# Transformer block with differential attention, convolution branch and grouped mixture of experts

A Trainium2 kernel in raw Bass, and a series of changes to it. Each change is traced through the code, then its result is given.

The kernel normalises the input, projects it through weight chunks in a ring of three slots, and runs differential attention over 16 steps beside a gated convolution branch. VectorE and TensorE then route each token to two experts and pack the tokens into blocks of 64 rows, with a block count in `count_i` and an expert number per block in `small_i`. After `routed` rises to 1, the engines run a loop of `nblk` trips: the sync engine loads expert weights into `moe_w`, TensorE multiplies, ScalarE copies the result into `y_sb`, and GpSimd scatters it to `y_dram` by the row numbers in `idx`. The sync engine then loads the expert rows back into `dense`, which is a view of `moe_w`, for the final normalisation. All order between engines comes from hand-placed semaphores, with per-trip counts such as `y_ready` at `b + 1` and `y_out` at `16 * b`.

## The inputs

The reference program's inputs, by name, type and shape:

~~~text
x: float32 [1, 512, 1024]
w_in: float32 [1, 1024, 4608]
lambda_q1: float32 [1, 64]
lambda_k1: float32 [1, 64]
lambda_q2: float32 [1, 64]
lambda_k2: float32 [1, 64]
g_subln: float32 [1, 128]
rel_bias: float32 [32, 4]
w_attn_up: float32 [1, 512, 1024]
w_dw: float32 [1, 31, 512]
b_dw: float32 [1, 512]
g_conv_ln: float32 [1, 512]
b_conv_ln: float32 [1, 512]
w_conv_pw2: float32 [1, 512, 1024]
b_conv_pw2: float32 [1, 1024]
w_out: float32 [1, 1024, 1024]
g_mix: float32 [1, 1024]
g_ffn: float32 [1, 1024]
w_router_group: float32 [1, 1024, 8]
b_router_group: float32 [1, 8]
w_router_expert: float32 [1, 1024, 64]
b_router_expert: float32 [1, 64]
w_exp_gate: float32 [1, 64, 1024, 512]
w_exp_up: float32 [1, 64, 1024, 512]
w_exp_down: float32 [1, 64, 512, 1024]
g_final: float32 [1024]
~~~

## The kernel

This version passes the check below. Parts that the changes do not touch are left out, as marked.

~~~python
import math
from contextlib import ExitStack
import numpy as np
import concourse.bass as bass
from concourse import mybir
F32 = mybir.dt.float32
I32 = mybir.dt.int32
U32 = mybir.dt.uint32
ALU = mybir.AluOpType
ACT = mybir.ActivationFunctionType
X = mybir.AxisListType.X
P = 128
SEQ, D = 512, 1024
T = SEQ // P
KD = D // P
CHUNK = 64
HEADS, HD, VD = 4, 64, 128
CW = 512
KC = CW // P
TAPS = 31
BUCKETS, MAX_DIST = 32, 128
GROUPS, EPG = 8, 8
NE = GROUPS * EPG
DE = 512
BLK = 64
MAXB = 80
NW = 512
EPS = 1e-6
LAM_INIT = 0.8 - 0.6 * math.exp(0.0)
NEG = -3.0e38
FAR = 1.0e6
NBANK = 3
VEC_ROWS = [("g_mix", KD), ("b_pw2", KD), ("b_dw", KC), ("g_ln", KC), ("b_ln", KC), ("g_sub", 1)]
VEC, NVEC = {}, 0
# ... lines 35 to 37 left out
CONST = {}
# ... lines 39 to 43 left out
NCONST = _at
def constants():
    c = np.zeros((P, NCONST), np.float32)
    def put(name, value):
        a, w = CONST[name]
        value = np.asarray(value, np.float32)
        c[:value.shape[0], a:a + w] = value
# ... lines 51 to 55 left out
    put("pos", np.tile(np.arange(BLK), (P, 1)))
    put("block", np.tile(np.arange(MAXB + 1), (P, 1)))
    put("lane8", np.tile(np.arange(EPG), (P, 1)))
# ... lines 59 to 91 left out
PLAN = plan()
AT = {key: n for n, key in enumerate(PLAN)}
CHUNKS = ["glu_b", "glu_a", "q", "k", "v", "g0", "g1", "g2", "g3", "pw2", "up", "o0", "o1"]
LAST_TILE = {"glu_b": ("glu_b", 3), "glu_a": ("glu_a", 3), "q": ("q", 3), "k": ("k", 3), "v": ("v", 3),
             "g0": ("gate", 3), "g1": ("gate", 7), "g2": ("gate", 11), "g3": ("gate", 15),
             "pw2": ("yc", KD - 1), "up": ("ya", KD - 1), "o0": ("out", 6), "o1": ("out", 7)}
NRING = 3
def block_kernel(nc, a, out):
    def ap(name):
        return a[name]
    y_dram = nc.dram_tensor("expert_rows", [4 * SEQ, D // 2], F32, kind="Internal").ap()
    bias_dram = nc.dram_tensor("bias_rows", [HEADS, 5 * P], F32, kind="Internal").ap()
    with ExitStack() as ctx:
        def sb(name, shape, dt=F32):
            return ctx.enter_context(nc.sbuf_tensor("sb_" + name, shape, dt))
        def ps(name, shape):
            return ctx.enter_context(nc.psum_tensor("ps_" + name, shape, F32))
        def sem(name):
            return ctx.enter_context(nc.semaphore(name))
        consts = sb("consts", [P, NCONST])
        x = sb("x", [P, T, D])
        hT = sb("hT", [P, KD, SEQ])
        ring = sb("ring", [P, NRING, KD, NW])
        moe_w = sb("moe_w", [P, 6, 4, DE])
        v_sb = sb("v_sb", [P, T, CW])
        scratch = sb("scratch", [P, 4096])
        pad = sb("pad", [P, KC, SEQ + TAPS - 1])
        conv = sb("conv", [P, KC, SEQ])
        strip = sb("strip", [P, HEADS, SEQ])
        g_ffn = sb("g_ffn", [P, D])
        small = sb("small", [P, 512])
        rows29 = sb("rows29", [NVEC, P])
        taps_row = sb("taps_row", [TAPS, CW])
        rb_sb = sb("rb_sb", [BUCKETS, HEADS])
        lam_in = sb("lam_in", [P, 4, HD])
        w_r = sb("w_r", [P, KD, GROUPS + NE])
        b_r = sb("b_r", [P, GROUPS + NE])
        vec = sb("vec", [P, NVEC])
        taps = sb("taps", [P, KC, TAPS])
        def const(name, rows=P):
            at, w = CONST[name]
            return consts[0:rows, at:at + w]
        ident = const("ident")
        dense = moe_w[:, :, :, :].rearrange("p a b c -> p (a b c)")
        gates = dense[:, 0:16 * SEQ].rearrange("p (m s) -> p m s", s=SEQ)
# ... lines 137 to 155 left out
        def h2T(t):
            return dense[:, t * D:(t + 1) * D].rearrange("p (c s) -> p c s", s=P)
        spare = [[v_sb[:, :, :].rearrange("p t n -> p (t n)"), 0], [conv[:, :, :].rearrange("p t n -> p (t n)"), 0],
                 [strip[:, :, :].rearrange("p t n -> p (t n)"), 0]]
        def temp(*shape, rows=P):
            n = math.prod(shape)
            place = next(s for s in spare if s[1] + n <= 2048)
            view = place[0][0:rows, place[1]:place[1] + n]
            place[1] += n
            if len(shape) == 2:
                view = view.rearrange("p (a b) -> p a b", b=shape[1])
            if len(shape) == 3:
                view = view.rearrange("p (a b c) -> p a b c", b=shape[1], c=shape[2])
            if len(shape) == 4:
                view = view.rearrange("p (a b c d) -> p a b c d", b=shape[1], c=shape[2], d=shape[3])
            return view
        at_row, ge = temp(2 * T, P), temp(2 * T, MAXB + 1)
        in_block, at_pos = temp(2 * T, MAXB), temp(2 * T, BLK)
        hot_e, hot_sum = temp(2, T, NE), temp(T, NE)
        logits, sel, rank = temp(T, GROUPS + NE), temp(T, GROUPS, EPG), temp(T, NE)
        g_e, hot_g, hot_1, hot_2, le = (temp(T, EPG) for _ in range(5))
        gbest, code, m1, m2, d_e, gden, eden = (temp(T) for _ in range(7))
        eblk_b, table_m = temp(P, rows=NE), temp(MAXB, rows=NE)
        ecount, eblk, eend, ecmp = temp(1, rows=NE), temp(1, rows=NE), temp(1, rows=NE), temp(SEQ // BLK, rows=NE)
        first_slot, dest64, dblk, dpos = temp(NE), temp(2 * T), temp(2 * T), temp(2 * T)
        bank = [ps(f"proj{i}", [P, 512]) for i in range(NBANK)]
        ps_s = ps("scores", [P, 2, 512])
        ps_t = ps("aT", [P, 512])
        ps_o = ps("o", [P, 512])
        ps_oT = ps("oT", [P, P])
        ps_gu, ps_rows, ps_hTb = bank
        ps_actT = ps_t
        ps_y, ps_slots = ps_s[:, 0, :], ps_s[:, 1, :]
        in_const, in_small, in_bcast = sem("in_const"), sem("in_small"), sem("in_bcast")
        in_x = [sem(f"in_x{t}") for t in range(T)]
        in_ring = [sem(f"in_ring{i}") for i in range(NRING)]
        in_router = sem("in_router")
        bias_out, in_strip = sem("bias_out"), sem("in_strip")
        tile_done = sem("tile_done")
        bank_out = [sem(f"bank_out{i}") for i in range(NBANK)]
        link_v = sem("link_v")
        link_s = sem("link_s")
        x_sq, x_rms, xn_ready = sem("x_sq"), sem("x_rms"), sem("xn_ready")
        tick_set = sem("tick_set")
        eps_set, conv_step, var_step = sem("eps_set"), sem("conv_step"), sem("var_step")
        vec_ready = sem("vec_ready")
        rb_done, rb_ready = sem("rb_done"), sem("rb_ready")
        lam_sum, lam_exp = sem("lam_sum"), sem("lam_exp")
        pad_zero = sem("pad_zero")
        scores_done = sem("scores_done")
        max_ready, exp_ready = sem("max_ready"), sem("exp_ready")
        a_ready, aT_done, aT_ready = sem("a_ready"), sem("aT_done"), sem("aT_ready")
        o_done, o_sq, o_rms = sem("o_done"), sem("o_sq"), sem("o_rms")
        on_ready, oT_done, oT_ready = sem("on_ready"), sem("oT_done"), sem("oT_ready")
        xc_ready, sq_ready = sem("xc_ready"), sem("sq_ready")
        ln_std, ln_ready, u_ready = sem("ln_std"), sem("ln_ready"), sem("u_ready")
        gate_ready, merged = sem("gate_ready"), sem("merged")
        x2_sq, x2_rms = sem("x2_sq"), sem("x2_rms")
        h2_ready = sem("h2_ready")
        logits_done, g_exp_in, g_exp = sem("logits_done"), sem("g_exp_in"), sem("g_exp")
        e_exp_in, e_exp = sem("e_exp_in"), sem("e_exp")
        hot_ready, count_done = sem("hot_ready"), sem("count_done")
        nblk_ready, start_done = sem("nblk_ready"), sem("start_done")
        table_in, table_done, slots_in, slots_done = sem("table_in"), sem("table_done"), sem("slots_in"), sem("slots_done")
        in_w = [sem(f"in_w{i}") for i in range(6)]
        gu_used, down_used = sem("gu_used"), sem("down_used")
        hot_b, rows_done, rows_ready = sem("hot_b"), sem("rows_done"), sem("rows_ready")
        hTb_done, hTb_ready = sem("hTb_done"), sem("hTb_ready")
        sig_b_ready, act_ready = sem("sig_b_ready"), sem("act_ready")
        actT_done, actT_ready = sem("actT_done"), sem("actT_ready")
        y_ready, idx_ready, y_out = sem("y_ready"), sem("idx_ready"), sem("y_out")
        routed = sem("routed")
        loop_v = sem("loop_v")
        in_gfin, in_y = sem("in_gfin"), [sem(f"in_y{t}") for t in range(T)]
        z_ready, z_sq, z_rms, fin_ready, out_done = sem("z_ready"), sem("z_sq"), sem("z_rms"), sem("fin_ready"), sem("out_done")
        col = [0]
        def cols(n):
            col[0] += n
            assert col[0] <= 512
            return small[:, col[0] - n:col[0]]
        ssq, rms, rstd = cols(T), cols(T), cols(T)
        lam_dot, lam_e, neg_lam, gsub = cols(2), cols(2), cols(1), cols(1)
        nmax, esum, erec = cols(4), cols(4), cols(4)
        osq, orms, orstd = cols(2), cols(2), cols(2)
        ssq2, rms2, rstd2 = cols(T), cols(T), cols(T)
        ssq3, rms3, rstd3 = cols(T), cols(T), cols(T)
        wts = cols(2 * T)
        dest = cols(2 * T)
        small_i = sb("small_i", [P, MAXB], I32)
        count_i = sb("count_i", [1, 1], I32)
        slots = sb("slots", [P, MAXB])
        idx = sb("idx", [P, 2], U32)
        tick = sb("tick", [1, 2])
        onorm = sb("onorm", [P, 2, P])
        sq2 = sb("sq2", [P, 2, SEQ])
        ln = sb("ln", [P, SEQ])
        eps_col = small[:, 511:512]
        w_in = ap("w_in")[0].rearrange("(c p) n -> p c n", p=P)
        OQ, OK, OV, OG = 0, 512, 1024, 1536
        chunk_src = {
            "glu_b": w_in[:, :, OG + CW:OG + 2 * CW], "glu_a": w_in[:, :, OG:OG + CW],
            "q": w_in[:, :, OQ:OQ + NW], "k": w_in[:, :, OK:OK + NW], "v": w_in[:, :, OV:OV + NW],
        }
        for j in range(4):
            at = OG + 2 * CW + j * NW
            chunk_src[f"g{j}"] = w_in[:, :, at:at + NW]
        w_out = ap("w_out")[0].rearrange("(c p) n -> p c n", p=P)
        chunk_src["o0"], chunk_src["o1"] = w_out[:, :, 0:NW], w_out[:, :, NW:D]
        def chunk(name):
            i = CHUNKS.index(name) % NRING
            if name in ("up", "pw2"):
                return ring[:, i, :, :].rearrange("p (c h) n -> p c (h n)", c=KC)
            return ring[:, i, :, :]
        def chunk_ready(eng, name):
            n = CHUNKS.index(name)
            eng.wait_ge(in_ring[n % NRING], 16 * (n // NRING + 1))
        def tile_ready(eng, kind, m):
            eng.wait_ge(tile_done, AT[kind, m] + 1)
        def copied(kind, m):
            return bank_out[AT[kind, m] % NBANK]
        def tile_out(eng, kind, m):
            eng.wait_ge(copied(kind, m), AT[kind, m] // NBANK + 1)
        def bank_of(kind, m):
            return bank[AT[kind, m] % NBANK]
        STEPS = HEADS * T
        block = ctx.enter_context(nc.Block())
        @block.sync
        def _(sp):
            for t in range(T):
                sp.dma_start(x[:, t, :], ap("x")[0, t * P:(t + 1) * P, :]).then_inc(in_x[t], 16)
            for n, name in enumerate(CHUNKS):
                if n >= NRING:
                    tile_ready(sp, *LAST_TILE[CHUNKS[n - NRING]])
                if name in ("up", "pw2"):
                    src = ap("w_attn_up" if name == "up" else "w_conv_pw2")[0].rearrange("(c p) n -> p c n", p=P)
                    sp.dma_start(chunk(name), src).then_inc(in_ring[n % NRING], 16)
                else:
                    sp.dma_start(chunk(name), chunk_src[name]).then_inc(in_ring[n % NRING], 16)
                if name == "q":
                    sp.dma_start(g_ffn[:, :], ap("g_ffn")[0].partition_broadcast(P)).then_inc(in_router, 16)
                    sp.dma_start(b_r[:, 0:GROUPS], ap("b_router_group")[0].partition_broadcast(P)).then_inc(in_router, 16)
                    sp.dma_start(b_r[:, GROUPS:], ap("b_router_expert")[0].partition_broadcast(P)).then_inc(in_router, 16)
                    sp.dma_start(w_r[:, :, 0:GROUPS],
                                 ap("w_router_group")[0].rearrange("(p c) n -> p c n", c=KD)).then_inc(in_router, 16)
                    sp.dma_start(w_r[:, :, GROUPS:],
                                 ap("w_router_expert")[0].rearrange("(p c) n -> p c n", c=KD)).then_inc(in_router, 16)
            sp.wait_ge(routed, 1)
            sp.dma_start(g_fin[:, :], ap("g_final").partition_broadcast(P)).then_inc(in_gfin, 16)
            nblk = sp.value_load(count_i[0:1, 0:1], min_val=1, max_val=MAXB)
            wg = ap("w_exp_gate")[0].rearrange("e (p h c) f -> e h p c f", h=2, c=4)
            wu = ap("w_exp_up")[0].rearrange("e (p h c) f -> e h p c f", h=2, c=4)
            wd = ap("w_exp_down")[0].rearrange("e (h j p) n -> e h p j n", h=2, p=P)
            with sp.Fori(0, nblk) as b:
                e = sp.value_load(small_i[0:1, bass.ds(b, 1)], min_val=0, max_val=NE - 1)
                for half in range(2):
                    sp.wait_ge(routed, 1)
                    sp.wait_ge(gu_used, 2 * b)
                    for i, w in ((2 * half, wg), (2 * half + 1, wu)):
                        sp.dma_start(moe_w[:, i, :, :],
                                     w[bass.ds(e, 1), half].rearrange("e p c f -> (e p) c f")).then_inc(in_w[i], 16)
                for half in range(2):
                    sp.wait_ge(routed, 1)
                    sp.wait_ge(down_used, b)
                    sp.dma_start(moe_w[:, 4 + half, :, :].rearrange("p (j q) n -> p j (q n)", j=2),
                                 wd[bass.ds(e, 1), half].rearrange("e p j n -> (e p) j n")).then_inc(in_w[4 + half], 16)
            sp.wait_ge(y_out, 16 * nblk)
            for t in range(T):
                dst = dense[:, t * 2048:(t + 1) * 2048]
                sp.dma_start(dst, y_dram[4 * t * P:4 * (t + 1) * P, :].rearrange("(p r) n -> p (r n)", r=4))\
                    .then_inc(in_y[t], 16)
            for t in range(T):
                sp.wait_ge(fin_ready, t + 1)
                sp.dma_start(out[0, t * P:(t + 1) * P, :], x[:, t, :]).then_inc(out_done, 16)
            sp.wait_ge(out_done, 16 * T)
        @block.gpsimd
        def _(pool):
            pool.memset(pad[:, :, 0:TAPS - 1], 0.0).then_inc(pad_zero, 1)
            pool.memset(tick[:, :], 0.0).then_inc(tick_set, 1)
            pool.wait_ge(tick_set, 1)
            pool.wait_ge(rb_ready, 2)
            pool.dma_start(bias_dram, scratch[0:HEADS, 0:5 * P]).then_inc(bias_out, 16)
            pool.wait_ge(bias_out, 16)
            for h in range(HEADS):
                row = bias_dram[h, 0:SEQ]
                pool.dma_start(strip[:, h, :], bass.AP(tensor=row.tensor, offset=row.offset, ap=[[1, P], [1, SEQ]]))\
                    .then_inc(in_strip, 16)
            pool.wait_ge(routed, 1)
            nblk = pool.value_load(count_i[0:1, 0:1], min_val=1, max_val=MAXB)
            with pool.Fori(0, nblk) as b:
                pool.wait_ge(y_ready, b + 1)
                pool.wait_ge(tick_set, b + 1)
                pool.tensor_tensor(tick[:, 1:2], tick[:, 0:1], tick[:, 0:1], ALU.mult).then_inc(tick_set, 1)
                pool.indirect_dma_start(
                    out=y_dram, out_offset=bass.IndirectOffsetOnAxis(ap=idx[:, 0:1], axis=0),
                    in_=y_sb[:, 0, :], in_offset=None, bounds_check=4 * SEQ - 1, oob_is_err=False).then_inc(y_out, 16)
        @block.scalar
        def _(act_e):
            n_link = [0]
            def link(ins):
                n_link[0] += 1
                ins.then_inc(link_s, 1)
                act_e.wait_ge(link_s, n_link[0])
            act_e.dma_start(consts[:, :], ap("consts")).then_inc(in_const, 16)
            at = 0
            for name, rows in VEC_ROWS:
                src = {"g_mix": "g_mix", "b_pw2": "b_conv_pw2", "b_dw": "b_dw", "g_ln": "g_conv_ln",
                       "b_ln": "b_conv_ln", "g_sub": "g_subln"}[name]
# ... lines 363 to 369 left out
            for t in range(T):
                act_e.wait_ge(in_x[t], 16)
                act_e.activation(xn[:, t, :], x[:, t, :], ACT.Square, scale=D ** -0.5,
                                 accum_out=ssq[:, t:t + 1]).then_inc(x_sq, 1)
            act_e.wait_ge(x_sq, T)
# ... lines 375 to 399 left out
            def exps(s):
                act_e.wait_ge(max_ready, s + 1)
                n = P * (s % T + 1)
                for m in range(2):
                    j = 2 * (s % 2) + m
                    act_e.activation(s_sb[:, s % 2, m, 0:n], s_sb[:, s % 2, m, 0:n], ACT.Exp,
                                     bias=nmax[:, j:j + 1], accum_out=esum[:, j:j + 1]).then_inc(exp_ready, 1)
            def copy_aT(s):
                act_e.wait_ge(aT_done, s + 1)
                if s >= 2:
                    act_e.wait_ge(o_done, s - 1)
                n = P * (s % T + 1)
                act_e.activation(aT[:, s % 2, 0:n], ps_t[:, 0:n], ACT.Copy).then_inc(aT_ready, 1)
            def square_o(s):
                act_e.wait_ge(o_done, s + 1)
                if s >= 2:
                    act_e.wait_ge(oT_done, s - 1)
                    act_e.wait_ge(o_rms, s - 1)
                link(act_e.activation(onorm[:, s % 2, :], ps_o[:, 0:P], ACT.Square,
                                      scale=VD ** -0.5, accum_out=osq[:, s % 2:s % 2 + 1]))
                act_e.activation(orms[:, s % 2:s % 2 + 1], osq[:, s % 2:s % 2 + 1], ACT.Sqrt,
                                 bias=eps_col).then_inc(o_sq, 1)
            for s in range(STEPS + 2):
                if 1 <= s <= STEPS:
                    copy_aT(s - 1)
                if s < STEPS:
                    exps(s)
                    tile_ready(act_e, "gate", s)
                    act_e.activation(gates[:, s, :], bank_of("gate", s)[:, :], ACT.Copy).then_inc(copied("gate", s), 1)
                if s == 7:
                    for c in range(KC):
                        act_e.wait_ge(xc_ready, c + 1)
                        if c >= 2:
                            act_e.wait_ge(var_step, c - 1)
                        act_e.activation(sq2[:, c % 2, :], conv[:, c, :], ACT.Square, scale=CW ** -0.5)\
                            .then_inc(sq_ready, 1)
                if s == 9:
# ... lines 437 to 450 left out
            for t in range(T):
                tile_out(act_e, "out", 2 * t)
                tile_out(act_e, "out", 2 * t + 1)
                act_e.activation(h2[:, t, :], x[:, t, :], ACT.Square, scale=D ** -0.5,
                                 accum_out=ssq2[:, t:t + 1]).then_inc(x2_sq, 1)
                act_e.wait_ge(x2_sq, t + 1)
# ... lines 457 to 460 left out
                                 ACT.Copy).then_inc(copied("hT", 2 * t + 1), 1)
            act_e.wait_ge(g_exp_in, 1)
            act_e.activation(g_e, g_e, ACT.Exp).then_inc(g_exp, 1)
            act_e.wait_ge(e_exp_in, 1)
            act_e.activation(d_e, d_e, ACT.Exp).then_inc(e_exp, 1)
            act_e.wait_ge(routed, 1)
            nblk = act_e.value_load(count_i[0:1, 0:1], min_val=1, max_val=MAXB)
            with act_e.Fori(0, nblk) as b:
                act_e.wait_ge(gu_used, 2 * b + 2)
                act_e.activation(sig, ps_gu[:, 0:256], ACT.Sigmoid).then_inc(sig_b_ready, 1)
                act_e.wait_ge(actT_done, b + 1)
                act_e.activation(actT, ps_actT[:, 0:256].rearrange("p (c s) -> p c s", s=P), ACT.Copy)\
                    .then_inc(actT_ready, 1)
                act_e.wait_ge(down_used, b + 1)
                act_e.wait_ge(y_out, 16 * b)
                act_e.wait_ge(idx_ready, b + 1)
                act_e.activation(y_sb[:, 0, :], ps_y, ACT.Copy).then_inc(y_ready, 1)
            for t in range(T):
                act_e.wait_ge(z_ready, t + 1)
                act_e.activation(h2[:, t, :], x[:, t, :], ACT.Square, scale=D ** -0.5,
                                 accum_out=ssq3[:, t:t + 1]).then_inc(z_sq, 1)
                act_e.wait_ge(z_sq, t + 1)
                act_e.activation(rms3[:, t:t + 1], ssq3[:, t:t + 1], ACT.Sqrt, bias=eps_col).then_inc(z_rms, 1)
        @block.vector
        def _(dve):
            n_link = [0]
            def link(ins):
                n_link[0] += 1
                ins.then_inc(link_v, 1)
                dve.wait_ge(link_v, n_link[0])
            dve.memset(small[:, 511:512], EPS).then_inc(eps_set, 1)
            tile_ready(dve, "vec", 0)
            link(dve.tensor_copy(vec[:, :], bank_of("vec", 0)[:, 0:NVEC]))
            dve.tensor_scalar(gsub, vec[:, VEC["g_sub"]:VEC["g_sub"] + 1], 1.0 - LAM_INIT, None, ALU.mult)\
                .then_inc(vec_ready, 1)
            dve.tensor_copy(taps[:, :, :], bank_of("vec", 0)[:, P:P + KC * 32].rearrange("p (c k) -> p c k", k=32)[:, :, 0:TAPS])\
# ... lines 497 to 499 left out
            for t in range(T):
                dve.tensor_scalar(xn[:, t, :], x[:, t, :], rstd[:, t:t + 1], None, ALU.mult).then_inc(xn_ready, 1)
            dve.wait_ge(in_bcast, 64)
            for j in range(2):
# ... lines 504 to 506 left out
            for c in range(1, KD, 2):
                tile_ready(dve, "xT", c)
                dve.tensor_scalar(hT[:, c, :], bank_of("xT", c)[:, :], vec[:, VEC["g_mix"] + c:VEC["g_mix"] + c + 1],
                                  None, ALU.mult).then_inc(copied("xT", c), 1)
            for h in range(HEADS):
                tile_ready(dve, "strip", h)
                dst = bank_of("strip", h)
                link(dve.tensor_copy(strip[:, h, 0:3 * P], dst[:, 0:3 * P]))
                dve.tensor_tensor(strip[:, h, 3 * P:4 * P], dst[:, 3 * P:4 * P], const("mask"), ALU.add)\
                    .then_inc(copied("strip", h), 1)
            dve.wait_ge(pad_zero, 1)
# ... lines 518 to 523 left out
            link(dve.tensor_tensor(neg_lam, lam_e[:, 1:2], lam_e[:, 0:1], ALU.subtract))
            link(dve.tensor_scalar(neg_lam, neg_lam, -LAM_INIT, None, ALU.add))
            for m in range(KC):
                tile_out(dve, "glu_a", m)
# ... lines 528 to 539 left out
            def add_bias(s):
                h, i = s // T, s % T
                n = P * (i + 1)
                dve.wait_ge(scores_done, s + 1)
                if s >= 2:
                    dve.wait_ge(a_ready, s - 1)
                link(dve.tensor_tensor(
                    s_sb[:, s % 2, :, 0:n], ps_s[:, :, 0:n],
                    strip[:, h, SEQ - n:SEQ].unsqueeze(1).to_broadcast([P, 2, n]), ALU.add))
                dve.tensor_reduce(nmax[:, 2 * (s % 2):2 * (s % 2) + 2], s_sb[:, s % 2, :, 0:n], X, ALU.max, negate=True)\
                    .then_inc(max_ready, 1)
            def combine(s):
                n = P * (s % T + 1)
                j = 2 * (s % 2)
                dve.wait_ge(exp_ready, 2 * s + 2)
                link(dve.reciprocal(erec[:, j:j + 2], esum[:, j:j + 2]))
                link(dve.tensor_tensor(erec[:, j + 1:j + 2], erec[:, j + 1:j + 2], neg_lam, ALU.mult))
                link(dve.tensor_scalar(s_sb[:, s % 2, 1, 0:n], s_sb[:, s % 2, 1, 0:n], erec[:, j + 1:j + 2], None, ALU.mult))
                if s >= 2:
                    dve.wait_ge(aT_done, s - 1)
                dve.scalar_tensor_tensor(out=a_sb[:, s % 2, 0:n], in0=s_sb[:, s % 2, 0, 0:n], scalar=erec[:, j:j + 1],
                                         in1=s_sb[:, s % 2, 1, 0:n], op0=ALU.mult, op1=ALU.add).then_inc(a_ready, 1)
            def norm_o(s):
                b = s % 2
                dve.wait_ge(o_sq, s + 1)
                link(dve.reciprocal(orstd[:, b:b + 1], orms[:, b:b + 1]))
                if s >= 2:
                    dve.wait_ge(oT_done, s - 1)
                dve.tensor_scalar(onorm[:, b, :], ps_o[:, 0:P], orstd[:, b:b + 1], None, ALU.mult)\
                    .then_inc(o_rms, 1)
            def copy_oT(s):
                h, i = s // T, s % T
                dve.wait_ge(oT_done, s + 1)
                dve.tensor_scalar(oT[:, h, i * P:(i + 1) * P], ps_oT[:, :], gsub, None, ALU.mult)\
                    .then_inc(oT_ready, 1)
# ... lines 575 to 625 left out
            NR = GROUPS + NE
# ... lines 627 to 629 left out
            def over(v, n):
                return v.unsqueeze(2).to_broadcast([P, v.shape[1], n])
            def first_max(values, best, code, hot):
                link(dve.tensor_reduce(best, values, X, ALU.max))
                link(dve.tensor_tensor(hot, values, over(best, EPG), ALU.is_equal))
                link(dve.tensor_scalar(hot, hot, -float(EPG), None, ALU.mult))
                link(dve.tensor_tensor(hot, hot, lane8, ALU.add))
                link(dve.tensor_reduce(code, hot, X, ALU.min))
                link(dve.tensor_tensor(hot, hot, over(code, EPG), ALU.is_equal))
            lane8 = const("lane8").unsqueeze(1).to_broadcast([P, T, EPG])
            first_max(logits[:, :, 0:GROUPS], gbest, code, hot_g)
            dve.tensor_tensor(g_e, logits[:, :, 0:GROUPS], over(gbest, EPG), ALU.subtract).then_inc(g_exp_in, 1)
# ... lines 642 to 659 left out
            link(dve.tensor_reduce(gden, g_e, X, ALU.add))
            dve.wait_ge(e_exp, 1)
            link(dve.tensor_scalar(eden, d_e, 1.0, None, ALU.add))
            link(dve.tensor_tensor(eden, eden, gden, ALU.mult))
            w_tk = wts.rearrange("p (t k) -> p t k", k=2)
            link(dve.reciprocal(w_tk[:, :, 0], eden))
            link(dve.tensor_tensor(w_tk[:, :, 1], w_tk[:, :, 0], d_e, ALU.mult))
            dve.wait_ge(count_done, 1)
            link(dve.tensor_copy(ecount, ps_t[0:NE, 0:1]))
            link(dve.tensor_scalar(ecmp, const("block", NE)[:, 0:SEQ // BLK], float(BLK), ecount, ALU.mult, ALU.is_lt))
            link(dve.tensor_reduce(eblk, ecmp, X, ALU.add))
            dve.tensor_scalar(eblk_b, const("ones", NE), eblk, None, ALU.mult).then_inc(nblk_ready, 1)
            dve.wait_ge(start_done, 1)
            link(dve.tensor_scalar(first_slot, ps_t[:, 64:64 + NE], float(BLK), None, ALU.mult))
            link(dve.tensor_scalar(eend, ps_t[0:NE, 128:129], 0.0, None, ALU.add))
            link(dve.tensor_copy(count_i[0:1, 0:1], ps_t[0:1, 192:193]))
            dve.tensor_scalar(table_m, const("block", NE)[:, 0:MAXB], eend, None, ALU.is_ge).then_inc(table_in, 1)
            link(dve.tensor_tensor(rank, ps_o[:, 0:T * NE].rearrange("p (t e) -> p t e", t=T),
                                   first_slot.unsqueeze(1).to_broadcast([P, T, NE]), ALU.add))
            d_tk = dest.rearrange("p (t k) -> p t k", k=2)
            for k in range(2):
                link(dve.tensor_tensor(hot_sum, hot_e[:, k], rank, ALU.mult))
                link(dve.tensor_reduce(d_tk[:, :, k], hot_sum, X, ALU.add))
            blocks64 = const("block").unsqueeze(1).to_broadcast([P, 2 * T, MAXB + 1])
            link(dve.tensor_scalar(dest64, dest, 1.0 / BLK, None, ALU.mult))
            link(dve.tensor_tensor(ge, over(dest64, MAXB + 1), blocks64, ALU.is_ge))
            link(dve.tensor_reduce(dblk, ge, X, ALU.add))
            link(dve.scalar_tensor_tensor(out=dpos, in0=dblk, scalar=-float(BLK), in1=dest, op0=ALU.mult, op1=ALU.add))
            link(dve.tensor_scalar(dpos, dpos, float(BLK), None, ALU.add))
            link(dve.tensor_tensor(in_block, ge[:, :, 0:MAXB], ge[:, :, 1:MAXB + 1], ALU.subtract))
            pos8 = const("pos").unsqueeze(1).to_broadcast([P, 2 * T, BLK])
            link(dve.tensor_tensor(at_pos, over(dpos, BLK), pos8, ALU.is_equal))
            link(dve.tensor_tensor(at_row[:, :, 0:BLK], at_pos, over(const("row"), BLK), ALU.mult))
            dve.tensor_copy(at_row[:, :, BLK:P], at_row[:, :, 0:BLK]).then_inc(slots_in, 1)
            dve.wait_ge(slots_done, 1)
            link(dve.tensor_scalar(slots[:, :], ps_slots[:, 0:MAXB], 0.0, FAR, ALU.is_equal, ALU.mult))
            link(dve.scalar_tensor_tensor(out=slots[:, :], in0=ps_slots[:, 0:MAXB], scalar=const("half"), in1=slots[:, :],
                                          op0=ALU.add, op1=ALU.add))
            dve.wait_ge(table_done, 1)
            link(dve.tensor_scalar(small_i[0:1, :], ps_t[0:1, 256:256 + MAXB], float(NE - 1), None, ALU.min))
            hot_k = onehot2.rearrange("p t k s -> p (t k) s")
            def next_onehot(before, after):
                if before is not None:
                    dve.wait_ge(loop_v, before)
                dve.tensor_tensor(hot_k, over(dest, BLK), pos8, ALU.is_equal).then_inc(loop_v, 1)
                dve.wait_ge(loop_v, after)
                dve.tensor_scalar(dest, dest, -float(BLK), None, ALU.add).then_inc(loop_v, 1)
                dve.tensor_tensor(onehot, onehot2[:, :, 0, :], onehot2[:, :, 1, :], ALU.add).then_inc(hot_b, 1)
            dve.engine_nop().then_inc(routed, 1)
            next_onehot(None, 1)
            nblk = dve.value_load(count_i[0:1, 0:1], min_val=1, max_val=MAXB)
            dve.wait_ge(rows_done, 1)
            dve.tensor_copy(rows_sb, ps_rows[:, :]).then_inc(rows_ready, 1)
            dve.wait_ge(hTb_done, 1)
            dve.tensor_copy(hTb, ps_hTb[:, :].rearrange("p (c s) -> p c s", s=P)).then_inc(hTb_ready, 1)
            with dve.Fori(0, nblk) as b:
                dve.wait_ge(rows_done, b + 1)
                next_onehot(3 * b + 2, 3 * b + 3)
                dve.wait_ge(y_out, 16 * b)
                dve.tensor_copy(idx[:, 0:1], slots[:, bass.ds(b, 1)]).then_inc(idx_ready, 1)
                dve.wait_ge(sig_b_ready, b + 1)
                dve.tensor_tensor(gsig, ps_gu[:, 0:256], sig, ALU.mult).then_inc(loop_v, 1)
# ... lines 722 to 738 left out
            for t in range(T):
                dve.wait_ge(z_rms, t + 1)
                link(dve.reciprocal(rstd3[:, t:t + 1], rms3[:, t:t + 1]))
                dve.scalar_tensor_tensor(out=x[:, t, :], in0=x[:, t, :], scalar=rstd3[:, t:t + 1], in1=g_fin[:, :],
                                         op0=ALU.mult, op1=ALU.mult).then_inc(fin_ready, 1)
        @block.tensor
        def _(pe):
            mm = pe.matmul
            def open_tile(kind, m):
                n = AT[kind, m]
                if n >= NBANK:
                    pe.wait_ge(bank_out[n % NBANK], n // NBANK)
                return bank[n % NBANK]
            def columns(kind, m, name, j, src):
                dst = open_tile(kind, m)
                w = chunk(name)
                k = src.shape[1]
                for c in range(k):
                    last = mm(dst[:, :], w[:, c, j * P:(j + 1) * P], src[:, c, :], start=c == 0, stop=c == k - 1)
                last.then_inc(tile_done, 1)
# ... lines 759 to 778 left out
            for kind, name in (("glu_b", "glu_b"), ("glu_a", "glu_a"), ("q", "q"), ("k", "k")):
# ... lines 780 to 782 left out
                if kind == "glu_b":
                    pe.wait_ge(in_strip, 16 * HEADS)
                    for h in range(HEADS):
                        dst = open_tile("strip", h)
                        mm(dst[:, :], const("flip"), strip[:, h, :], start=True, stop=True).then_inc(tile_done, 1)
            chunk_ready(pe, "v")
            for t in range(T):
# ... lines 790 to 806 left out
            def transpose_a(s):
                pe.wait_ge(a_ready, s + 1)
                if s:
                    pe.wait_ge(aT_ready, s)
                for j in range(s % T + 1):
                    last = pe.transpose(ps_t[:, j * P:(j + 1) * P], a_sb[:, s % 2, j * P:(j + 1) * P], ident)
                last.then_inc(aT_done, 1)
            def products(s):
                h, i = s // T, s % T
                pe.wait_ge(aT_ready, s + 1)
                if s:
                    pe.wait_ge(o_rms, s)
                for j in range(i + 1):
                    tile_out(pe, "v", j)
                    last = mm(ps_o[:, 0:P], aT[:, s % 2, j * P:(j + 1) * P],
                              v_sb[:, j, h * VD:(h + 1) * VD], start=j == 0, stop=j == i)
                last.then_inc(o_done, 1)
            def transpose_o(s):
                pe.wait_ge(o_rms, s + 1)
                if s:
                    pe.wait_ge(oT_ready, s)
                pe.transpose(ps_oT[:, :], onorm[:, s % 2, :], ident).then_inc(oT_done, 1)
            for s in range(STEPS + 2):
                if 1 <= s <= STEPS:
# ... lines 831 to 872 left out
            NR = GROUPS + NE
            def router(t):
                tile_out(pe, "hT", 2 * t)
                tile_out(pe, "hT", 2 * t + 1)
                for c in range(KD):
                    last = mm(ps_s[:, 0, t * NR:(t + 1) * NR], h2T(t)[:, c, :], w_r[:, c, :], start=c == 0, stop=c == KD - 1)
                if t == T - 1:
                    last.then_inc(logits_done, 1)
# ... lines 881 to 902 left out
            mm(ps_t[0:NE, 128:129], ident[0:NE, 0:NE], eblk, start=False, stop=True)
            mm(ps_t[0:1, 192:193], eblk, ones[0:NE, 0:1], start=True, stop=True).then_inc(start_done, 1)
            pe.wait_ge(table_in, 1)
            mm(ps_t[0:1, 256:256 + MAXB], ones[0:NE, 0:1], table_m, start=True, stop=True).then_inc(table_done, 1)
            pe.wait_ge(slots_in, 1)
            for j in range(2 * T):
                last = mm(ps_slots[:, 0:MAXB], at_row[:, j, :], in_block[:, j, :], start=j == 0, stop=j == 2 * T - 1)
            last.then_inc(slots_done, 1)
            def gather():
                for g in range(2):
                    for t in range(T):
                        last = mm(ps_rows[g * BLK:(g + 1) * BLK, :], onehot[:, t, :], h2[:, t, g * NW:(g + 1) * NW],
                                  start=t == 0, stop=t == T - 1)
                last.then_inc(rows_done, 1)
            def transpose_rows():
                for c in range(4):
                    last = pe.transpose(ps_hTb[:, c * P:(c + 1) * P], rows_sb[:, c * P:(c + 1) * P], ident)
                last.then_inc(hTb_done, 1)
            pe.wait_ge(routed, 1)
            nblk = pe.value_load(count_i[0:1, 0:1], min_val=1, max_val=MAXB)
            pe.wait_ge(hot_b, 1)
# ... lines 924 to 926 left out
            with pe.Fori(0, nblk) as b:
# ... lines 928 to 945 left out
                for half in range(2):
                    pe.wait_ge(in_w[4 + half], 16 * b + 16)
                    down = moe_w[:, 4 + half, :, :].rearrange("p (j q) n -> p j (q n)", j=2)
                    for j in range(2):
                        for g in range(2):
                            last = mm(ps_y[g * BLK:(g + 1) * BLK, :], actT[:, j, half * BLK:(half + 1) * BLK],
                                      down[:, j, g * NW:(g + 1) * NW], start=half + j == 0, stop=half * j == 1)
                last.then_inc(down_used, 1)
                pe.wait_ge(rows_ready, b + 2)
                transpose_rows()
_INS = ["x", "w_in", "lambda_q1", "lambda_k1", "lambda_q2", "lambda_k2", "g_subln", "rel_bias", "w_attn_up", "w_dw",
        "b_dw", "g_conv_ln", "b_conv_ln", "w_conv_pw2", "b_conv_pw2", "w_out", "g_mix", "g_ffn", "w_router_group",
        "b_router_group", "w_router_expert", "b_router_expert", "w_exp_gate", "w_exp_up", "w_exp_down", "g_final"]
def kernel(**inputs):
# ... lines 960 to 963 left out
    for name in _INS:
        v = np.ascontiguousarray(inputs[name])
        arrays[f"in_{name}"] = v
        a[name] = nc.dram_tensor(f"in_{name}", v.shape, mybir.dt.from_np(v.dtype), kind="ExternalInput").ap()
    arrays["in_consts"] = constants()
    a["consts"] = nc.dram_tensor("in_consts", (P, NCONST), F32, kind="ExternalInput").ap()
    out = nc.dram_tensor("out_0", (1, SEQ, D), F32, kind="ExternalOutput").ap()
# ... lines 971 to 974 left out
~~~

## The check

Each version is built for the chip and then run in the instruction-level simulator with its race detector on. The run must end, and the outputs must be finite and agree with the reference within bounds. A version can fail by a data race (a PSUM bank conflict among them), a semaphore race, a deadlock, NaN or inf, wrong values, a read of memory that it has not written, or a refusal by the build. The simulator fills memory that was never written with NaN and refuses most reads of bytes that still belong to an earlier tile.

## Change 1, to the kernel above

~~~diff
--- before.py
+++ after.py
@@ -196,7 +196,6 @@
         link_v = sem("link_v")
         link_s = sem("link_s")
         x_sq, x_rms, xn_ready = sem("x_sq"), sem("x_rms"), sem("xn_ready")
-        tick_set = sem("tick_set")
         eps_set, conv_step, var_step = sem("eps_set"), sem("conv_step"), sem("var_step")
         vec_ready = sem("vec_ready")
         rb_done, rb_ready = sem("rb_done"), sem("rb_ready")
@@ -217,6 +216,7 @@
         hot_ready, count_done = sem("hot_ready"), sem("count_done")
         nblk_ready, start_done = sem("nblk_ready"), sem("start_done")
         table_in, table_done, slots_in, slots_done = sem("table_in"), sem("table_done"), sem("slots_in"), sem("slots_done")
+        routed = sem("routed")
         in_w = [sem(f"in_w{i}") for i in range(6)]
         gu_used, down_used = sem("gu_used"), sem("down_used")
         hot_b, rows_done, rows_ready = sem("hot_b"), sem("rows_done"), sem("rows_ready")
@@ -224,7 +224,6 @@
         sig_b_ready, act_ready = sem("sig_b_ready"), sem("act_ready")
         actT_done, actT_ready = sem("actT_done"), sem("actT_ready")
         y_ready, idx_ready, y_out = sem("y_ready"), sem("idx_ready"), sem("y_out")
-        routed = sem("routed")
         loop_v = sem("loop_v")
         in_gfin, in_y = sem("in_gfin"), [sem(f"in_y{t}") for t in range(T)]
         z_ready, z_sq, z_rms, fin_ready, out_done = sem("z_ready"), sem("z_sq"), sem("z_rms"), sem("fin_ready"), sem("out_done")
@@ -308,16 +307,15 @@
             with sp.Fori(0, nblk) as b:
                 e = sp.value_load(small_i[0:1, bass.ds(b, 1)], min_val=0, max_val=NE - 1)
                 for half in range(2):
-                    sp.wait_ge(routed, 1)
                     sp.wait_ge(gu_used, 2 * b)
                     for i, w in ((2 * half, wg), (2 * half + 1, wu)):
                         sp.dma_start(moe_w[:, i, :, :],
                                      w[bass.ds(e, 1), half].rearrange("e p c f -> (e p) c f")).then_inc(in_w[i], 16)
                 for half in range(2):
-                    sp.wait_ge(routed, 1)
                     sp.wait_ge(down_used, b)
                     sp.dma_start(moe_w[:, 4 + half, :, :].rearrange("p (j q) n -> p j (q n)", j=2),
                                  wd[bass.ds(e, 1), half].rearrange("e p j n -> (e p) j n")).then_inc(in_w[4 + half], 16)
+            sp.wait_ge(down_used, nblk)
             sp.wait_ge(y_out, 16 * nblk)
             for t in range(T):
                 dst = dense[:, t * 2048:(t + 1) * 2048]
@@ -330,8 +328,6 @@
         @block.gpsimd
         def _(pool):
             pool.memset(pad[:, :, 0:TAPS - 1], 0.0).then_inc(pad_zero, 1)
-            pool.memset(tick[:, :], 0.0).then_inc(tick_set, 1)
-            pool.wait_ge(tick_set, 1)
             pool.wait_ge(rb_ready, 2)
             pool.dma_start(bias_dram, scratch[0:HEADS, 0:5 * P]).then_inc(bias_out, 16)
             pool.wait_ge(bias_out, 16)
@@ -342,9 +338,9 @@
             pool.wait_ge(routed, 1)
             nblk = pool.value_load(count_i[0:1, 0:1], min_val=1, max_val=MAXB)
             with pool.Fori(0, nblk) as b:
+                pool.wait_ge(idx_ready, b + 1)
                 pool.wait_ge(y_ready, b + 1)
-                pool.wait_ge(tick_set, b + 1)
-                pool.tensor_tensor(tick[:, 1:2], tick[:, 0:1], tick[:, 0:1], ALU.mult).then_inc(tick_set, 1)
+                pool.wait_ge(routed, 1)
                 pool.indirect_dma_start(
                     out=y_dram, out_offset=bass.IndirectOffsetOnAxis(ap=idx[:, 0:1], axis=0),
                     in_=y_sb[:, 0, :], in_offset=None, bounds_check=4 * SEQ - 1, oob_is_err=False).then_inc(y_out, 16)
@@ -473,7 +469,6 @@
                     .then_inc(actT_ready, 1)
                 act_e.wait_ge(down_used, b + 1)
                 act_e.wait_ge(y_out, 16 * b)
-                act_e.wait_ge(idx_ready, b + 1)
                 act_e.activation(y_sb[:, 0, :], ps_y, ACT.Copy).then_inc(y_ready, 1)
             for t in range(T):
                 act_e.wait_ge(z_ready, t + 1)
~~~

The change removes the `tick` work and `tick_set`, moves the declaration of `routed`, drops the `routed` waits from the sync engine's loop, adds a final `down_used` wait, and moves the `idx_ready` wait from ScalarE to GpSimd. Two things are to be checked: whether each `indirect_dma_start` reads `idx` only after its block's copy, and whether the `moe_w` loads follow every earlier use of those bytes.

`dve.tensor_copy(idx[:, 0:1], slots[:, bass.ds(b, 1)]).then_inc(idx_ready, 1)` runs once per trip, so a count of `b + 1` means that block `b`'s copy is complete. GpSimd now waits for that count itself. VectorE waits for `y_out` at `16 * b` before each copy, so the next column cannot replace block `b`'s until that block's DMA has added its 16. `y_sb` is covered by `y_ready` at `b + 1`, and ScalarE refills it only after `y_out` at `16 * b`. Both operands are fenced on each side.

The sync engine still executes `sp.wait_ge(routed, 1)` before the `g_fin` load, ahead of the loop on the same queue. `routed` rises once, to 1, so the deleted waits for the same value added no order. Later trips are held by `gu_used` at `2 * b` and `down_used` at `b`. TensorE raises `down_used` once per trip, so the added wait for `nblk` is reached, and the loads into `dense` follow the last trip's matmuls.

Verdict: it passes the check.

Result: the version passed the check.

## Change 2, to the kernel above

~~~diff
--- before.py
+++ after.py
@@ -342,9 +342,9 @@
             pool.wait_ge(routed, 1)
             nblk = pool.value_load(count_i[0:1, 0:1], min_val=1, max_val=MAXB)
             with pool.Fori(0, nblk) as b:
+                pool.wait_ge(idx_ready, b + 1)
                 pool.wait_ge(y_ready, b + 1)
-                pool.wait_ge(tick_set, b + 1)
-                pool.tensor_tensor(tick[:, 1:2], tick[:, 0:1], tick[:, 0:1], ALU.mult).then_inc(tick_set, 1)
+                pool.wait_ge(routed, 1)
                 pool.indirect_dma_start(
                     out=y_dram, out_offset=bass.IndirectOffsetOnAxis(ap=idx[:, 0:1], axis=0),
                     in_=y_sb[:, 0, :], in_offset=None, bounds_check=4 * SEQ - 1, oob_is_err=False).then_inc(y_out, 16)
@@ -473,7 +473,6 @@
                     .then_inc(actT_ready, 1)
                 act_e.wait_ge(down_used, b + 1)
                 act_e.wait_ge(y_out, 16 * b)
-                act_e.wait_ge(idx_ready, b + 1)
                 act_e.activation(y_sb[:, 0, :], ps_y, ACT.Copy).then_inc(y_ready, 1)
             for t in range(T):
                 act_e.wait_ge(z_ready, t + 1)
~~~

The change replaces the `tick_set` wait and `tick` multiply in GpSimd's loop with waits on `idx_ready` and `routed`, and drops ScalarE's `idx_ready` wait. Two things are to be checked: whether the `indirect_dma_start` is ordered after the writes of both `idx` and `y_sb` for its block, and whether no remaining wait needs `tick_set` to exceed the count its `memset` gives.

GpSimd's trip `b` waits for `idx_ready` at `b + 1`, raised by VectorE's `dve.tensor_copy(idx[:, 0:1], slots[:, bass.ds(b, 1)])`, and for `y_ready` at `b + 1`, raised by ScalarE's copy into `y_sb`. The DMA needs both, and both counts grow by one per trip. ScalarE no longer waits for VectorE's `idx_ready`, but GpSimd takes it directly. Against early refills, VectorE and ScalarE each wait for `y_out` at `16 * b`, which block `b - 1`'s DMA completes. `routed` is already 1 when GpSimd enters the loop, because the same wait precedes `pool.value_load`, so its in-loop wait passes on every trip. Each DMA follows its own block's two writes.

`pool.memset(tick[:, :], 0.0).then_inc(tick_set, 1)` gives a count of 1. `pool.wait_ge(tick_set, 1)`, just below it, asks for 1. The wait for `b + 1` is deleted in the same hunk as the multiply that raised the count beyond 1, so demand and supply agree at 1 and GpSimd is not held.

Verdict: it passes the check.

Result: the version passed the check.

## Change 3, to the kernel above

~~~diff
--- before.py
+++ after.py
@@ -343,8 +343,6 @@
             nblk = pool.value_load(count_i[0:1, 0:1], min_val=1, max_val=MAXB)
             with pool.Fori(0, nblk) as b:
                 pool.wait_ge(y_ready, b + 1)
-                pool.wait_ge(tick_set, b + 1)
-                pool.tensor_tensor(tick[:, 1:2], tick[:, 0:1], tick[:, 0:1], ALU.mult).then_inc(tick_set, 1)
                 pool.indirect_dma_start(
                     out=y_dram, out_offset=bass.IndirectOffsetOnAxis(ap=idx[:, 0:1], axis=0),
                     in_=y_sb[:, 0, :], in_offset=None, bounds_check=4 * SEQ - 1, oob_is_err=False).then_inc(y_out, 16)
~~~

The change removes the `tick_set` wait and the `tick` multiply from GpSimd's block loop and leaves the rest in place. Two things are to be checked: whether the single wait on `y_ready`, through ScalarE's wait on `idx_ready`, orders the write of `idx` before the `indirect_dma_start`, and whether nothing else depends on `tick[:, 1:2]` or on later counts of `tick_set`.

The order for `idx` passes through three engines. VectorE copies one column of `slots` into `idx` and raises `idx_ready` to `b + 1`. ScalarE waits for that count, and its copy into `y_sb` raises `y_ready` to `b + 1` when it completes. GpSimd waits for that count and then issues the DMA. In the other direction, VectorE and ScalarE both wait for `y_out` at `16 * b`, so the buffers are refilled only after `b` DMAs have each added 16. `y_ready` alone thus places both writes before the read.

The deleted multiply read `tick[:, 0:1]` and wrote `tick[:, 1:2]`. The DMA's operands are `y_dram`, `idx[:, 0:1]` and `y_sb[:, 0, :]`, so the product fed nothing there. On the semaphore, the `memset` adds 1 and the surviving `pool.wait_ge(tick_set, 1)` needs 1. The wait that grew with `b` went with its only per-trip increment, so every remaining demand on `tick_set` is met before the loop begins.

Verdict: it passes the check.

Result: the version passed the check.

## Change 4, on top of change 1

~~~diff
--- before.py
+++ after.py
@@ -244,7 +244,6 @@
         count_i = sb("count_i", [1, 1], I32)
         slots = sb("slots", [P, MAXB])
         idx = sb("idx", [P, 2], U32)
-        tick = sb("tick", [1, 2])
         onorm = sb("onorm", [P, 2, P])
         sq2 = sb("sq2", [P, 2, SEQ])
         ln = sb("ln", [P, SEQ])
@@ -667,8 +666,8 @@
             dve.wait_ge(start_done, 1)
             link(dve.tensor_scalar(first_slot, ps_t[:, 64:64 + NE], float(BLK), None, ALU.mult))
             link(dve.tensor_scalar(eend, ps_t[0:NE, 128:129], 0.0, None, ALU.add))
+            dve.tensor_scalar(table_m, const("block", NE)[:, 0:MAXB], eend, None, ALU.is_ge).then_inc(table_in, 1)
             link(dve.tensor_copy(count_i[0:1, 0:1], ps_t[0:1, 192:193]))
-            dve.tensor_scalar(table_m, const("block", NE)[:, 0:MAXB], eend, None, ALU.is_ge).then_inc(table_in, 1)
             link(dve.tensor_tensor(rank, ps_o[:, 0:T * NE].rearrange("p (t e) -> p t e", t=T),
                                    first_slot.unsqueeze(1).to_broadcast([P, T, NE]), ALU.add))
             d_tk = dest.rearrange("p (t k) -> p t k", k=2)
~~~

The change deletes the unused buffer `tick` and issues the `table_m` comparison, which increments `table_in`, before the copy into `count_i`. Two things are to be checked: whether VectorE's read of `ps_t[0:1, 192:193]` is kept apart from TensorE's write to `ps_t` that `table_in` releases, and whether `count_i` is written before `routed` lets the engines load it.

`ps_t` is `ps("aT", [P, 512])`, 512 fp32 values or 2048 bytes per partition, exactly one bank. TensorE waits for `table_in` at 1 and then writes `ps_t[0:1, 256:256 + MAXB]` on partition 0. The `table_m` comparison, which raises `table_in` when it completes, is now issued before the copy that reads `ps_t[0:1, 192:193]`, also on partition 0. The `link` around that copy increments `link_v` and makes VectorE wait; TensorE does not wait for it. Once the comparison completes, the matmul and the copy are both free to run. Their columns differ, but the Trainium skill's page "PSUM — Partial Sum Buffer" counts any two engines in the same bank and 32-partition quadrant at the same time as a collision, reads included, with no arbitration.

`count_i` keeps its order: the linked copy finishes before VectorE goes on to `dve.engine_nop().then_inc(routed, 1)`, which the loading engines wait for. The first place fails: VectorE's read of `ps_t` races TensorE's write to the same bank.

Verdict: it fails with a data race.

Result: the version failed with a data race.

~~~text
PsumBankConflict: PSUM bank conflict (core 0): PE WRITE(ps_aT) and the earlier DVE READ(ps_aT) both use PSUM bank 5, partitions 0-31, and nothing orders them: the earlier instruction is DVE instruction #402 and engine PE is only synchronized with DVE instructions through #401. Two engines may not access one 2048-byte PSUM bank within the same 32-partition quadrant at the same time, reads included and whether or not their bytes overlap (here partitions 0-0 on DVE and 0-0 on PE): the bank is one single-ported RAM per partition and the hardware does not arbitrate. On trn2 the NEFF runs to completion and NRT reports TRAINIUM_NC_ERROR_TYPE_PSUM_COLLISION (NRT_EXEC_COMPLETED_WITH_ERR, code 1004), a colliding read can return corrupted data and a colliding Activation or DVE write is mostly dropped; measured for every pairing of a PE write, an Activation read or write and a DVE read or write in one block, clean across quadrants and across banks. Order the two with a semaphore wait, or put them on different banks. (neuron-cc's scheduler fences such pairs, in a pass concourse does not run; Tile serializes the accesses to each PSUM bank.)
[cut]
~~~

## Change 5, on top of change 1

~~~diff
--- before.py
+++ after.py
@@ -244,7 +244,6 @@
         count_i = sb("count_i", [1, 1], I32)
         slots = sb("slots", [P, MAXB])
         idx = sb("idx", [P, 2], U32)
-        tick = sb("tick", [1, 2])
         onorm = sb("onorm", [P, 2, P])
         sq2 = sb("sq2", [P, 2, SEQ])
         ln = sb("ln", [P, SEQ])
@@ -315,7 +314,6 @@
                     sp.wait_ge(down_used, b)
                     sp.dma_start(moe_w[:, 4 + half, :, :].rearrange("p (j q) n -> p j (q n)", j=2),
                                  wd[bass.ds(e, 1), half].rearrange("e p j n -> (e p) j n")).then_inc(in_w[4 + half], 16)
-            sp.wait_ge(down_used, nblk)
             sp.wait_ge(y_out, 16 * nblk)
             for t in range(T):
                 dst = dense[:, t * 2048:(t + 1) * 2048]
~~~

The change deletes the unused buffer `tick` and removes the sync engine's wait on `down_used` after the block loop. Two things are to be checked: whether the wait on `y_out` at `16 * nblk` implies that TensorE has finished reading `moe_w` before the loads into `dense` overwrite it, and whether no instruction still names `tick`.

Each indirect DMA adds 16 to `y_out`, so `16 * nblk` is reached only when all `nblk` have completed. The last is issued after `y_ready` at `nblk`. ScalarE raises that count with a copy that follows `act_e.wait_ge(down_used, b + 1)`, which is `nblk` on the last trip. TensorE raises `down_used` on the last of the trip's down matmuls, after both halves. The loads cover `dense[:, 0:8192]`, four slots of 2048 columns, which are the gate and up weights; their matmuls come earlier on TensorE, since the down product uses their result. The Trainium skill's page "TensorE: Matmul & The Clock Gate" states that MATMULs complete in program order. The chain contains the deleted wait's whole condition, and the `transpose_rows()` that follows reads `rows_sb`.

The passing kernel's uses of `tick` are a `memset` and a multiply in the gpsimd block, which is printed whole. The version it starts from has neither, so the deleted buffer takes no operand away from an instruction.

Verdict: it passes the check.

Result: the version passed the check.

## Change 6, to the kernel above

~~~diff
--- before.py
+++ after.py
@@ -314,7 +314,6 @@
                         sp.dma_start(moe_w[:, i, :, :],
                                      w[bass.ds(e, 1), half].rearrange("e p c f -> (e p) c f")).then_inc(in_w[i], 16)
                 for half in range(2):
-                    sp.wait_ge(routed, 1)
                     sp.wait_ge(down_used, b)
                     sp.dma_start(moe_w[:, 4 + half, :, :].rearrange("p (j q) n -> p j (q n)", j=2),
                                  wd[bass.ds(e, 1), half].rearrange("e p j n -> (e p) j n")).then_inc(in_w[4 + half], 16)
~~~

The change removes the wait on `routed` ahead of the `w_exp_down` loads in the sync engine's block loop. Two things are to be checked: whether the earlier `routed` waits on that engine order the first loads into `moe_w[:, 4 + half]` after every previous use of those bytes, and whether `down_used` at `b` protects both halves in later iterations.

The sync engine executes `sp.wait_ge(routed, 1)` before the `g_fin` load, and again ahead of each gate and up pair inside the loop. Both stand before the `w_exp_down` loads on the same queue, and a sequencer waits before it dispatches the DMAs behind the wait. `routed` rises once, from `dve.engine_nop().then_inc(routed, 1)`, so it already holds 1 when the deleted wait would be met. The first loads into `moe_w[:, 4 + half]` issue after exactly the same event as before.

For later trips, each half waits for `down_used` at `b`. TensorE's loops run over `half`, `j` and `g`, eight matmuls, and only the final `last` carries `then_inc(down_used, 1)`. Matmuls start and complete in program order, so one increment covers the reads of slot 4 and slot 5 alike. On trip `b` the count `b` means that all earlier trips have finished with both halves, and on trip 0 the wait for 0 passes. Neither half is overwritten while it is still read.

Verdict: it passes the check.

Result: the version passed the check.

## Change 7, on top of change 2

~~~diff
--- before.py
+++ after.py
@@ -415,7 +415,7 @@
                 if s >= 2:
                     act_e.wait_ge(oT_done, s - 1)
                     act_e.wait_ge(o_rms, s - 1)
-                link(act_e.activation(onorm[:, s % 2, :], ps_o[:, 0:P], ACT.Square,
+                link(act_e.activation(onorm[:, s % 2, :], ps_o[:, (s % 2) * P:(s % 2 + 1) * P], ACT.Square,
                                       scale=VD ** -0.5, accum_out=osq[:, s % 2:s % 2 + 1]))
                 act_e.activation(orms[:, s % 2:s % 2 + 1], osq[:, s % 2:s % 2 + 1], ACT.Sqrt,
                                  bias=eps_col).then_inc(o_sq, 1)
@@ -473,6 +473,7 @@
                     .then_inc(actT_ready, 1)
                 act_e.wait_ge(down_used, b + 1)
                 act_e.wait_ge(y_out, 16 * b)
+                act_e.wait_ge(idx_ready, b + 1)
                 act_e.activation(y_sb[:, 0, :], ps_y, ACT.Copy).then_inc(y_ready, 1)
             for t in range(T):
                 act_e.wait_ge(z_ready, t + 1)
~~~

The change makes `square_o` read `ps_o` at a column offset chosen by the parity of `s`, and gives ScalarE its `idx_ready` wait back. Two things are to be checked: whether the columns `square_o` reads are those `products` wrote for the same step, and whether VectorE can always raise `idx_ready` to `b + 1` without waiting on ScalarE's pending copy into `y_sb`.

`products(s)` writes `mm(ps_o[:, 0:P], ...)` on every step, columns 0 to 127 whatever the parity of `s`. `norm_o` likewise reads `ps_o[:, 0:P]`. `square_o` now reads `ps_o[:, (s % 2) * P:(s % 2 + 1) * P]`. On step 0 that is columns 0 to 127, which match. On step 1 it is columns 128 to 255, while step 1's product has again gone to columns 0 to 127. `norm_o` waits for `o_sq` at `s + 1`, so `square_o` does run for step 1. The wider use `ps_o[:, 0:T * NE]` belongs to routing, after attention. Step 1 therefore squares part of `ps_o` that holds no result, and `osq[:, 1:2]` sums it.

The restored wait closes no circle. VectorE's copy into `idx` on trip `b` asks for `y_out` at `16 * b`, which is the earlier trips' DMAs, and does not wait for trip `b`'s copy into `y_sb`. The fault is met long before that loop, at step 1's read of unwritten columns of `ps_o`.

Verdict: it reads memory that it has not written, or goes out of bounds.

Result: the version read memory that it had not written, or went out of bounds.

~~~text
RuntimeError: Attempt to read data for psum tensor ps_o (id: 6) accessed memory that's uninitialized
~~~
